# A change to a kernel

A Trainium2 kernel in Tile. Each change is traced through the code before it is run; then its result is given, and at the end why.

## The inputs

From the reference program:

~~~python
D_MODEL = 1024
BATCH = 1
SEQ = 512
DEPTH = 1
MEM_LEN = 256
HEAD_DIM = 64
ATTN_WIDTH = D_MODEL // 2
N_Q_HEADS = ATTN_WIDTH // HEAD_DIM
N_KV_HEADS = N_Q_HEADS // 4
Q_PER_KV = N_Q_HEADS // N_KV_HEADS
WINDOW = 128
BLOCK = 128
CONV_CH = D_MODEL // 4
CONV_WIDTH = 31
MEM_WIDTH = D_MODEL // 4
N_MEM_HEADS = MEM_WIDTH // HEAD_DIM
MIX_WIDTH = ATTN_WIDTH + CONV_CH + MEM_WIDTH
ROPE_THETA = 500000.0
ROPE_DIM = HEAD_DIM // 4
D_FF = 256 * math.ceil(8 * D_MODEL / 3 / 256)
EPS = 1e-6
Q_COLS = N_Q_HEADS * HEAD_DIM
KV_COLS = N_KV_HEADS * HEAD_DIM
GLU_COLS = 2 * CONV_CH
MQ_COLS = N_MEM_HEADS * HEAD_DIM
IN_COLS = Q_COLS + 2 * KV_COLS + GLU_COLS + MQ_COLS
SPLITS = [Q_COLS, Q_COLS + KV_COLS, Q_COLS + 2 * KV_COLS, Q_COLS + 2 * KV_COLS + GLU_COLS]
kernel_name = "hymba_conformer_swa_sink_memory_layer"
_drawn_inputs = setup_inputs
def setup_inputs(seed: int = 0) -> dict:
    key = jax.random.key(seed)
    ks = jax.random.split(key, 32)
    f32 = jnp.float32
    def w(k, shape, fan_in):
        return jax.random.normal(k, shape, f32) * (fan_in ** -0.5)
    def gain(k, shape):
        return 1.0 + 0.05 * jax.random.normal(k, shape, f32)
    L = DEPTH
    start = jax.random.randint(ks[2], (BATCH, 1), 0, 1024, dtype=jnp.int32)
    positions = start + jnp.arange(SEQ, dtype=jnp.int32)[None, :]
    return {
        "x": jax.random.normal(ks[0], (BATCH, SEQ, D_MODEL), f32),
        "mem": jax.random.normal(ks[1], (BATCH, MEM_LEN, D_MODEL), f32),
        "positions": positions,
        "g_ffn1": gain(ks[3], (L, D_MODEL)),
        "w_ffn1_gate": w(ks[4], (L, D_MODEL, D_FF), D_MODEL),
        "w_ffn1_up": w(ks[5], (L, D_MODEL, D_FF), D_MODEL),
        "w_ffn1_down": w(ks[6], (L, D_FF, D_MODEL), D_FF),
        "g_mix": gain(ks[7], (L, D_MODEL)),
        "w_in": w(ks[8], (L, D_MODEL, IN_COLS), D_MODEL),
        "g_q": gain(ks[9], (L, HEAD_DIM)),
        "g_k": gain(ks[10], (L, HEAD_DIM)),
        "sinks": 0.5 * jax.random.normal(ks[11], (L, N_Q_HEADS), f32),
        "w_dw": w(ks[12], (L, CONV_WIDTH, CONV_CH), CONV_WIDTH),
        "b_dw": 0.02 * jax.random.normal(ks[13], (L, CONV_CH), f32),
        "g_conv_ln": gain(ks[14], (L, CONV_CH)),
        "b_conv_ln": 0.02 * jax.random.normal(ks[15], (L, CONV_CH), f32),
        "g_mem": gain(ks[16], (L, D_MODEL)),
        "w_mem_kv": w(ks[17], (L, D_MODEL, 2 * MQ_COLS), D_MODEL),
        "g_mq": gain(ks[18], (L, HEAD_DIM)),
        "g_mk": gain(ks[19], (L, HEAD_DIM)),
        "w_out": w(ks[20], (L, MIX_WIDTH, D_MODEL), MIX_WIDTH),
        "g_ffn2": gain(ks[21], (L, D_MODEL)),
        "w_ffn2_gate": w(ks[22], (L, D_MODEL, D_FF), D_MODEL),
        "w_ffn2_up": w(ks[23], (L, D_MODEL, D_FF), D_MODEL),
        "w_ffn2_down": w(ks[24], (L, D_FF, D_MODEL), D_FF),
    }
def setup_inputs(seed=0):
    import zlib
    import numpy as np
    out = dict(_drawn_inputs(seed))
    spreads = {}
    factors = {'g_ffn1': 2.764,
     'g_mix': 3.065,
     'g_q': 8.0,
     'g_k': 8.0,
     'sinks': 200.0,
     'b_dw': 19.486,
     'g_conv_ln': 15.702,
     'b_conv_ln': 41.492,
     'g_mem': 8.0,
     'g_mq': 8.0,
     'g_mk': 8.0,
     'g_ffn2': 2.888}
    for name, (base, spread) in spreads.items():
        noise = np.random.default_rng([zlib.crc32(name.encode()), seed]).standard_normal(out[name].shape)
        drawn = base * np.exp(spread * noise) if base else spread * noise
        out[name] = __import__('jax').numpy.asarray(drawn.astype(out[name].dtype))
    for name, factor in factors.items():
        out[name] = (out[name] * factor).astype(out[name].dtype)
    return out
~~~

## The kernel

This version passes the check below. Parts that the changes do not touch are left out, as marked.

~~~python
import math
from contextlib import ExitStack
import numpy as np
import concourse.bass as bass
import concourse.tile as tile
from concourse import mybir
F32 = mybir.dt.float32
F32R = mybir.dt.float32r
BF16 = mybir.dt.bfloat16
I32 = mybir.dt.int32
AF = mybir.ActivationFunctionType
ALU = mybir.AluOpType
AX = mybir.AxisListType
P = 128
T = 512
KT = 8
NF = 22
NB = 4
ML = 256
HD = 64
# ... lines 21 to 23 left out
C_G1, C_GM, C_G2, C_GMEM = 0, 8, 16, 24
# ... lines 25 to 29 left out
C_N = C_INVF + 1
STARTS = [[0], [1], [2, 3], [4, 5], [6, 7]]
# ... lines 32 to 34 left out
scoresM10 turnM00 turnM01 softM10 c softM11 weightsM1 facK c valuesM0 normK turnV c ropeK c turnM10 turnM11
pS0 ropeS0 pS1 sumA valuesM1 facA ropeS1 c c pS2 c scoresS01 c scoresS00 softS00 softS01 c weightsS0 ropeS2
pS3 scoresS10 softS10 c scoresS11 sumB facB turnS00 turnS01 softS11 scoresS20 c weightsS1 c out0_01 c c c
valuesS0 turnS10 scoresS21 out1_01 softS20 out1_2 ropeS3 softS21 c c turnS11 weightsS2 valuesS1 scoresS30
turnS20 out0_2 scoresS31 softS31 turnS21 softS30 out2_0123 out1_3 weightsS3 c out0_3 valuesS2 out3_0123 c
ln_mean ln_square turnS30 ln_var out4_0123 c turnS31 out5_0123 valuesS3 ln_swish
# ... lines 41 to 83 stand in the diff
        self.nc.vector.tensor_tensor(lo[:, c], raw[:, c], hi[:, c].bitcast(F32), op=ALU.subtract)
    def next(self):
# ... lines 86 to 93 stand in the diff
    keep = ctx.enter_context(tc.tile_pool(name="keep", bufs=1))
    wpool = ctx.enter_context(tc.tile_pool(name="wpool", bufs=1))
    tmp = ctx.enter_context(tc.tile_pool(name="tmp", bufs=1))
    psum = ctx.enter_context(tc.tile_pool(name="psum", bufs=1, space=bass.MemoryType.PSUM))
    uid = [0]
    def nm(s):
        uid[0] += 1
        return f"{s}_{uid[0]}"
    def mm_bank():
        return psum.tile([P, T], F32, tag="mm", name=nm("mm"), bufs=4)
    def sc_bank():
        return psum.tile([P, T], F32, tag="sc", name=nm("sc"), bufs=2)
    def tp_bank():
        return psum.tile([P, T], F32, tag="tp", name=nm("tp"), bufs=2)
    def work():
# ... lines 109 to 150 stand in the diff
    wact = small(4)
    DVE.memset(wact, 0.0)
    ACT.activation(wact, wact, AF.Silu)
    wps = tp_bank()
    for i in range(N_WARM):
        PE.matmul(wps, warm[:, :P], warm, start=True, stop=True)
    W.split_to(2)
    for ks in STARTS:
        nc.sync.dma_start(x[:, ks[0] : ks[-1] + 1], a["xT"][:, ks[0] : ks[-1] + 1])
        for i in range(2):
# ... lines 161 to 167 stand in the diff
    DVE.memset(pair, 0.0)
    DVE.memset(pair[0:64, 0:1], 1.0)
    DVE.memset(pair[64:128, 1:2], 1.0)
    avg = keep.tile([P, P], F32, name="avg")
    DVE.memset(avg, 1.0 / 256.0)
    rb = keep.tile([P, T], F32, name="rb")
    rtok = keep.tile([P, NB], F32, name="rtok")
    rtok2 = keep.tile([P, NB], F32, name="rtok2")
    def rsqrt(out, v, shape):
        n = int(np.prod(shape[1:]))
        h = small(n)[:, :n]
        yy = small(n)[:, :n]
        if len(shape) == 3:
            h = h.rearrange("p (a b) -> p a b", b=shape[2])
            yy = yy.rearrange("p (a b) -> p a b", b=shape[2])
        DVE.tensor_scalar(out.bitcast(I32), v.bitcast(I32), -0.5, float(0x5F3759DF), op0=ALU.mult, op1=ALU.add)
        DVE.tensor_scalar(h, v, -0.5, None, op0=ALU.mult)
        for _ in range(3):
            DVE.tensor_tensor(yy, out, out, op=ALU.mult)
            DVE.tensor_tensor(yy, yy, h, op=ALU.mult)
            DVE.scalar_tensor_tensor(out, yy, 1.5, out, op0=ALU.add, op1=ALU.mult)
    def mm3(ps, wh, wl, ks, hi, lo, first, last, woff=0):
        for i, k in enumerate(ks):
            w = slice((k - woff) * P, (k - woff + 1) * P)
# ... lines 192 to 203 stand in the diff
        def add(self, d, on_pool=False):
            sq = work() if d else tmp.tile([P, T], F32, tag="sqsum", name=nm("sqsum"), bufs=1)
            if on_pool:
                POOL.tensor_tensor(sq, x[:, d], x[:, d], op=ALU.mult)
            else:
                ACT.activation(sq, x[:, d], AF.Square)
            if d == 0:
                self.sum = sq
            elif d < KT - 1:
                POOL.tensor_tensor(self.sum, self.sum, sq, op=ALU.add)
            else:
                DVE.tensor_tensor(self.sum, self.sum, sq, op=ALU.add)
        def stats(self):
            self.ps = tp_bank()
            for b in range(NB):
                PE.matmul(self.ps[:, b : b + 1], self.sum[:, b * P : (b + 1) * P], ones, start=True, stop=True)
            v = small(NB)
            DVE.tensor_scalar(v, self.ps[:, :NB], 1.0 / 1024.0, EPS, op0=ALU.mult, op1=ALU.add)
            rsqrt(rtok, v, (P, NB))
            self.bc = work()
            DVE.tensor_copy(
                self.bc.rearrange("p (b m) -> p b m", b=NB), rtok.unsqueeze(2).to_broadcast([P, NB, P])
            )
        def spread(self):
            ps = tp_bank()
            for b in range(NB):
# ... lines 230 to 297 stand in the diff
        scaled_split(ks[0], C_G1)
        for i in range(2):
            W.split_piece(i, slice(ks[0] * P, (ks[-1] + 1) * P))
        for k in ks[1:]:
            scaled_split(k, C_G1)
    W.split_to(3)
    for k in range(KT):
        norm.add(k, on_pool=k < 4)
    mk = keep.tile([P, 2, ML], F32, name="mk")
    mv = keep.tile([P, 2, ML], F32, name="mv")
    cosb = keep.tile([P, T], F32, name="cosb")
    sinb = keep.tile([P, T], F32, name="sinb")
# ... lines 310 to 331 stand in the diff
                    g = par[:, C_GMEM + k : C_GMEM + k + 1]
                    r = raw[:, r0 + j * ML : r0 + (j + 1) * ML]
                    s = slice(j * ML, (j + 1) * ML)
                    ACT.activation(hi[:, s], r, AF.Identity, scale=g)
                    DVE.scalar_tensor_tensor(lo[:, s], r, g, hi[:, s].bitcast(F32), op0=ALU.mult, op1=ALU.subtract)
# ... lines 337 to 343 stand in the diff
        def sums():
            tot = st["tot"]
            ssum = tp_bank()
            for b in range(2):
                for j in range(2):
                    PE.matmul(ssum[:, b : b + 1], tot[:, j * ML + b * P : j * ML + (b + 1) * P], ones, start=j == 0, stop=j == 1)
            v = small(2)
            DVE.tensor_scalar(v, ssum[:, :2], 1.0 / 1024.0, EPS, op0=ALU.mult, op1=ALU.add)
            rm = keep.tile([P, 2], F32, name="rm")
            rsqrt(rm, v, (P, 2))
            st.update(rm=rm)
        def part1():
            mh, ml, rm = st["mh"], st["ml"], st["rm"]
            hk = lambda k: mh[k // 2][:, (k % 2) * ML : (k % 2 + 1) * ML]
            lk = lambda k: ml[k // 2][:, (k % 2) * ML : (k % 2 + 1) * ML]
            kps = mm_bank()
            stat = tp_bank()
            for t in range(2):
                wh, wl = W.next()
                mm3(kps[:, t * ML : (t + 1) * ML], wh, wl, range(8), hk, lk, True, True)
            sq = work()
            ACT.activation(sq, kps, AF.Square)
            ACT.activation(mk.rearrange("p t m -> p (t m)"), kps, AF.Identity, scale=par[:, C_GMK : C_GMK + 1])
            vps = mm_bank()
            for c in range(2):
                wh, wl = W.next()
                st[f"v{c}"] = (wh, wl)
            for b in range(2):
                o = vps[:, b * ML : (b + 1) * ML]
                for c in range(2):
                    wh, wl = st[f"v{c}"]
# ... lines 375 to 383 left out
            for t in range(2):
                for b in range(2):
                    c = (t * 2 + b) * 2
                    PE.matmul(stat[:, c : c + 2], sq[:, t * ML + b * P : t * ML + (b + 1) * P], pair, start=True, stop=True)
# ... lines 388 to 390 left out
            v3 = v.rearrange("p (t bh) -> p t bh", t=2)
# ... lines 392 to 395 left out
            DVE.tensor_scalar(v, v, EPS, None, op0=ALU.add)
# ... lines 397 to 401 left out
            bc = work()
            DVE.tensor_copy(bc.rearrange("p (c m) -> p c m", c=8), f.unsqueeze(2).to_broadcast([P, 8, HD]))
            st["bc"] = bc
        def part2():
            ps = tp_bank()
            for i in range(4):
                s = slice(i * P, (i + 1) * P)
                PE.transpose(ps[:, s], st["bc"][:, s], ident)
# ... lines 410 to 419 stand in the diff
        A1, A2 = 6.25, 17.0 / 512.0
        rest = TWO_PI - A1 - A2
        q = 2.0 ** -22
        A3 = round(rest / q) * q
        A4 = rest - A3
        B1 = 6.28125
        rest = TWO_PI - B1
# ... lines 427 to 432 stand in the diff
        DVE.tensor_scalar(k1, ang, 1.0 / (TWO_PI * 4096.0), MAGIC, op0=ALU.mult, op1=ALU.add)
        DVE.tensor_scalar(k1, k1, MAGIC, 4096.0, op0=ALU.subtract, op1=ALU.mult)
        for c in (A1, A2, A3):
            DVE.scalar_tensor_tensor(ang, k1, -c, ang, op0=ALU.mult, op1=ALU.add)
        DVE.scalar_tensor_tensor(u, k1, -A4, ang, op0=ALU.mult, op1=ALU.add)
        DVE.tensor_scalar(k2, u, 1.0 / TWO_PI, MAGIC, op0=ALU.mult, op1=ALU.add)
        DVE.tensor_scalar(k2, k2, MAGIC, None, op0=ALU.subtract)
        for c in (B1, B2, B3):
            DVE.scalar_tensor_tensor(ang, k2, -c, ang, op0=ALU.mult, op1=ALU.add)
        DVE.scalar_tensor_tensor(ang, k1, -A4, ang, op0=ALU.mult, op1=ALU.add)
        DVE.tensor_scalar(ang, ang, 3.1415925, -3.1415925, op0=ALU.min, op1=ALU.max)
        ACT.activation(sinb, ang, AF.Sin)
        ACT.activation(k1, ang, AF.Abs)
# ... lines 446 to 468 stand in the diff
    par, ident, x, rb, rtok, rtok2 = (e[n] for n in ("par", "ident", "x", "rb", "rtok", "rtok2"))
    ones, pair, avg, mk, mv, cosb, sinb = (e[n] for n in ("ones", "pair", "avg", "mk", "mv", "cosb", "sinb"))
# ... lines 471 to 478 stand in the diff
    vtok = mix.tile([P, NB, P], F32, name="vtok")
    for i in range(2):
        POOL.memset(pad[:, i, 0:30], 0.0)
    def qtile():
        return mix.tile([P, T], F32, tag="q", name=nm("q"), bufs=4)
    def ptile():
        return mix.tile([P, 2, ML], F32, tag="p", name=nm("p"), bufs=8)
    def pttile():
        return mix.tile([P, T], F32, tag="pt", name=nm("pt"), bufs=8)
    def proj():
        wh, wl = W.next()
        ps = mm_bank()
        mm3(ps, wh, wl, range(8), xhk, xlk, True, True)
        return ps
    def glu(i, ps_a, ps_g):
        t = work()
        DVE.tensor_tensor(t, ps_g, rb, op=ALU.mult)
        ACT.activation(t, t, AF.Sigmoid)
        t2 = work()
        DVE.tensor_tensor(t2, ps_a, rb, op=ALU.mult)
        DVE.tensor_tensor(pad[:, i, 30 : 30 + T], t2, t, op=ALU.mult)
    def taps():
        w = lambda i, j: par[:, C_WDW + i * TAPS + j : C_WDW + i * TAPS + j + 1]
# ... lines 502 to 512 left out
        for _ in range(n):
# ... lines 514 to 517 left out
        ACT.activation(raw, ps, AF.Identity, scale=par[:, gcol : gcol + 1])
        return sq
    def head_sums(sqs):
        st = tp_bank()
# ... lines 522 to 547 left out
        POOL.tensor_tensor(s, s, sinb, op=ALU.mult)
        DVE.tensor_tensor(u, q, cosb, op=ALU.mult)
        DVE.tensor_tensor(q, u, s, op=ALU.add)
    class Attend:
        def __init__(self, q, fac, nfac, kt, vt, windowed, t):
            self.q, self.fac, self.nfac, self.kt, self.vt, self.win, self.t = q, fac, nfac, kt, vt, windowed, t
            self.p, self.pt, self.banks = {}, {}, {}
            self.den = mix.tile([P, NB * 2], F32, tag="den", name=nm("den"), bufs=3)
            self.neg = mix.tile([P, NB * 2], F32, tag="neg", name=nm("neg"), bufs=3)
        def cols(self, n):
            return slice(P, 2 * P) if self.win and n == 0 else slice(0, 2 * P)
        def scores(self, j):
# ... lines 560 to 563 left out
            for i in range(2):
                n = 2 * j + i
                c = self.cols(n)
                for h in range(2):
                    rows = slice(h * HD, (h + 1) * HD)
                    ks = slice((n - 1) * P + c.start, (n - 1) * P + c.stop) if self.win else slice(0, ML)
# ... lines 570 to 573 left out
        def soft(self, j):
# ... lines 575 to 585 left out
            for h in range(2):
                ps = self.banks[j][h].rearrange("p (n k) -> p n k", n=2)
# ... lines 588 to 615 left out
        def turn(self, h):
            if self.win:
                slots = [(0, 0), (1, 0), (1, 1), (2, 1), (2, 2), (3, 2), (3, 3)]
                groups = [slots[:4], slots[4:]]
            else:
                groups = [[(n, b) for n in range(NB)] for b in range(2)]
            for g in groups:
                ps = tp_bank()
# ... lines 624 to 628 left out
                ACT.copy(s[:, :w], ps[:, :w])
                for i, (n, b) in enumerate(g):
                    self.pt[h, n, b] = (s, i)
        def values(self, yt):
            ps = tp_bank()
            if self.win:
                for n in range(NB):
                    for b in ([n - 1, n] if n else [0]):
                        for h in range(2):
                            s, i = self.pt[h, n, b]
                            PE.matmul(
                                ps[h * HD : (h + 1) * HD, n * P : (n + 1) * P], self.vt[:, b, h * HD : (h + 1) * HD],
                                s[:, i * P : (i + 1) * P], start=b == max(n - 1, 0), stop=b == n, skip_group_check=True,
                            )
            else:
                for b in range(2):
                    for h in range(2):
                        hh = (2 * self.t + h) * HD
                        s, _ = self.pt[h, 0, b]
                        PE.matmul(
                            ps[h * HD : (h + 1) * HD, :], self.vt[:, b, hh : hh + HD], s,
                            start=b == 0, stop=b == 1, skip_group_check=True,
# ... lines 651 to 658 stand in the diff
    mm3(ps_g, *h_g, range(7), xhk, xlk, True, False)
    mm3(ps_a, *h_a, [7], xhk, xlk, False, True)
    mm3(ps_g, *h_g, [7], xhk, xlk, False, True)
    norm.stats()
    DVE.tensor_tensor(rtok2, rtok, rtok, op=ALU.mult)
    ps_a1 = proj()
    norm.spread()
# ... lines 666 to 669 left out
    def project(name):
        ps = proj()
        if name == "V":
            v["vraw"] = work()
            ACT.copy(v["vraw"], ps)
        elif name == "K":
            v["sqK"] = head_stats(ps, kT, C_GK)
        else:
            v[name] = qtile()
            v["sq" + name] = head_stats(ps, v[name], C_GMQ if name[0] == "M" else C_GQ)
    def sums(name, *tiles):
        v["st" + name] = head_sums([v["sq" + t] for t in tiles])
    def factors(name, *tiles):
# ... lines 683 to 687 left out
        for i, t in enumerate(tiles):
            c = slice(8 * i, 8 * i + 8)
# ... lines 690 to 694 left out
    def key_factor():
        kfac = mix.tile([P, 8], F32, name="kfac")
        head_factor(v["stK"], 1, kfac, 1.0)
        v["kbc"] = work()
        DVE.tensor_copy(v["kbc"].rearrange("p (c m) -> p c m", c=8), kfac.unsqueeze(2).to_broadcast([P, 8, HD]))
    def transposed(src):
        ps = tp_bank()
        for b in range(NB):
            s = slice(b * P, (b + 1) * P)
            PE.transpose(ps[:, s], src[:, s], ident)
        return ps
    def key_norm():
        DVE.tensor_tensor(kT, kT, transposed(v["kbc"]), op=ALU.mult)
    def value_turn():
        DVE.tensor_tensor(
# ... lines 710 to 717 stand in the diff
        if d not in wa:
            wa[d] = W.next()
            banks[d] = mm_bank() if d < 4 else sc_bank()
        mm3(banks[d], *wa[d], ks, yhk, ylk, ks[0] == 0, False)
    def ln_mean():
        pump(TAPS)
        both = work()
        DVE.tensor_tensor(both, conv[:, 0], conv[:, 1], op=ALU.add)
        mean = tp_bank()
        PE.matmul(mean, avg, both, start=True, stop=True)
        for i in range(2):
            DVE.tensor_tensor(conv[:, i], conv[:, i], mean, op=ALU.subtract)
    def ln_square():
        v["csq"] = []
        for i in range(2):
            s = work()
            ACT.activation(s, conv[:, i], AF.Square)
            v["csq"].append(s)
        DVE.tensor_tensor(s, v["csq"][0], s, op=ALU.add)
    def ln_var():
        vs = tp_bank()
        for b in range(NB):
            PE.matmul(vs[:, b : b + 1], v["csq"][1][:, b * P : (b + 1) * P], ones, start=True, stop=True)
# ... lines 741 to 746 left out
    def ln_swish():
        ps = transposed(v["lbc"])
# ... lines 749 to 774 left out
        for ks in ("01", "2", "3", "0123"):
# ... lines 776 to 786 left out
    for d in range(6):
        mm3(banks[d], *wc[d // 4], [6, 7], yhk, ylk, False, True, woff=6 - 2 * (d % 4))
        finish(d)
    for d in range(6, KT):
        banks[d] = mm_bank()
        mm3(banks[d], *W.next(), range(6), yhk, ylk, True, False)
        mm3(banks[d], *wc[1], [6, 7], yhk, ylk, False, True, woff=6 - 2 * (d % 4))
        finish(d)
    return nxt
def _gate_up(g, u):
    return np.ascontiguousarray(
        np.stack([w[0].reshape(KT, P, NF, P).transpose(2, 1, 0, 3) for w in (g, u)], axis=1)
    )
def _columns(w):
    k, n = w.shape
    return np.ascontiguousarray(w.reshape(k // P, P, n // P, P).transpose(2, 1, 0, 3))
def _head_pairs(w):
    return w.reshape(w.shape[0], 2, 4, HD).transpose(0, 2, 1, 3).reshape(w.shape[0], 512)
def _layout(i):
    i = {k: np.asarray(v) for k, v in i.items()}
    out = {}
    out["xT"] = np.ascontiguousarray(i["x"][0].T.reshape(KT, P, T).transpose(1, 0, 2))
    out["memT"] = np.ascontiguousarray(i["mem"][0].T.reshape(KT, P, ML).transpose(1, 0, 2))
# ... lines 810 to 817 stand in the diff
    tiles = {"K": k, "V": v}
    tiles.update({f"M{t}": mq[:, t * P : (t + 1) * P] for t in range(2)})
    tiles.update({f"S{t}": q[:, t * P : (t + 1) * P] for t in range(4)})
    cols = [u[:, 0:128], u[:, 256:384], u[:, 128:256], u[:, 384:512]] + [tiles[t] for t in TILES]
    out["win"] = _columns(np.concatenate(cols, axis=1))
    w = i["w_mem_kv"][0]
    out["wmk"] = _columns(w[:, :256])
    out["wmv"] = np.ascontiguousarray(w[:, 256:].reshape(KT, P, 256).transpose(1, 0, 2))
    w = i["w_out"][0]
    r = np.concatenate([w[768:], _head_pairs(w[:512].T).T, w[512:768]], axis=0)
    two = lambda m: np.ascontiguousarray(m.reshape(2, P, KT, P).transpose(1, 2, 0, 3))
    out["wout_a"] = _columns(r[:512, :768])
    out["wout_b"] = two(r[512:768])
    out["wout_c"] = two(r[768:])
    out["wout_z"] = _columns(r[:768, 768:])
    par = np.zeros((P, C_N), np.float32)
    for c, n in ((C_G1, "g_ffn1"), (C_GM, "g_mix"), (C_G2, "g_ffn2"), (C_GMEM, "g_mem")):
        par[:, c : c + KT] = i[n][0].reshape(KT, P).T
    for c, n in ((C_GQ, "g_q"), (C_GK, "g_k"), (C_GMQ, "g_mq"), (C_GMK, "g_mk")):
        par[:, c] = np.tile(i[n][0], 2)
    for c, n in ((C_BDW, "b_dw"), (C_GLN, "g_conv_ln"), (C_BLN, "b_conv_ln")):
        par[:, c : c + 2] = i[n][0].reshape(2, P).T
    wd = i["w_dw"][0]
# ... lines 841 to 866 left out
~~~

## The check

Each version is built for the chip and then run in the instruction-level simulator with its race detector on. The run must end, and the outputs must be finite and agree with the reference within bounds. A version can fail by a data race, a semaphore race, a deadlock, NaN or inf, wrong values, a read of memory that it has not written, or a refusal by the build. The simulator fills memory that was never written with NaN and refuses most reads of bytes that still belong to an earlier tile. Tile gives a tile its slot at its first write; tiles of one tag take their slots in the order in which the code first writes them, while other ready work may be reordered; a deadlock over slots is found when the kernel is built.

## Change 1, to the kernel above

~~~diff
--- before.py
+++ after.py
@@ -41,43 +41,79 @@
 """.split()
 TILES = [s[1:] for s in ORDER if s[0] == "p"]
 ON_DVE = [(0,), (1, 3), (1, 3), (2, 3), (1, 3), (1, 3)]
-DOWN_CUTS = [(0, 8), (8, 16), (16, 22)]
+ROUNDS = [(0, 4), (4, 8), (8, 12), (12, 16), (16, 20), (20, 22)]
+N_DIRECT = 3
+N_ACT = 20
+SUM_BUFS = 3
+MEM_F = 18
+B_Q1, B_Q2, B_T3, B_T4, B_21, B_22, B_11 = range(7)
 class Weights:
-    def __init__(self, nc, pool, chunks, dma_ahead, conv_ahead, bufs):
-        self.nc, self.pool, self.chunks = nc, pool, chunks
+    def __init__(self, nc, pool, dma_ahead, conv_ahead, bufs):
+        self.nc, self.pool = nc, pool
         self.dma_ahead, self.conv_ahead, self.bufs = dma_ahead, conv_ahead, bufs
-        self.raw, self.split, self.piece = {}, {}, {}
+        self.loads, self.items = [], []
+        self.raw, self.after, self.split, self.piece = {}, {}, {}, {}
+        self.sums = {}
+        self.extra = None
         self.by_hand = 2
         self.loaded = self.done = self.at = 0
+    def add(self, ap):
+        self.loads.append(ap)
+        i = len(self.loads) - 1
+        self.items.append((i, ap.shape[1], "w", lambda: self.raw[i]))
+    def add_pair(self, gate, up):
+        self.loads += [gate, up]
+        i = len(self.loads) - 2
+        self.after[i + 1] = lambda: self.make_sums(i)
+        self.items.append((i, 1024, "w", lambda: self.raw[i]))
+        self.items.append((i + 1, 1024, "w", lambda: self.sums[i][0]))
+        self.items.append((i + 1, 1024, "w", lambda: self.sums[i][1]))
+        self.items.append((i + 1, 512, "v", lambda: self.raw[i + 1][:, 512:]))
+    def make_sums(self, i):
+        nc = self.nc
+        g, u = self.raw[i], self.raw[i + 1]
+        s12 = self.extra.tile([P, 1024], F32, tag="sum", name=f"s12_{i}", bufs=SUM_BUFS)
+        s43 = self.extra.tile([P, 1024], F32, tag="sum", name=f"s43_{i}", bufs=SUM_BUFS)
+        l, r = slice(0, 512), slice(512, 1024)
+        nc.vector.tensor_tensor(s12[:, l], u[:, l], u[:, r], op=ALU.add)
+        nc.vector.tensor_tensor(s12[:, r], g[:, l], s12[:, l], op=ALU.add)
+        nc.vector.tensor_tensor(s43[:, l], g[:, r], s12[:, r], op=ALU.add)
+        nc.gpsimd.tensor_tensor(s43[:, r], g[:, l], u[:, l], op=ALU.add)
+        self.sums[i] = (s12, s43)
     def load_to(self, n):
-        while self.loaded < min(n, len(self.chunks)):
+        while self.loaded < min(n, len(self.loads)):
             i = self.loaded
-            ap = self.chunks[i]
-            cols = ap.shape[1]
+            ap = self.loads[i]
             raw = self.pool.tile([P, 1024], F32, tag="wraw", name=f"wraw{i}", bufs=self.bufs[0])
-            self.raw[i] = (raw, cols)
+            self.raw[i] = raw
             if i >= self.by_hand:
-                self.nc.sync.dma_start(raw[:, :cols], ap)
+                self.nc.sync.dma_start(raw[:, : ap.shape[1]], ap)
             self.loaded += 1
     def split_to(self, n):
         nc = self.nc
-        while self.done < min(n, len(self.chunks)):
+        while self.done < min(n, len(self.items)):
             i = self.done
-            self.load_to(i + 1)
-            raw, cols = self.raw.pop(i)
-            hi = self.pool.tile([P, 1024], F32R, tag="whi", name=f"whi{i}", bufs=self.bufs[1])
-            lo = self.pool.tile([P, 1024], F32R, tag="wlo", name=f"wlo{i}", bufs=self.bufs[2])
+            need, cols, tag, src = self.items[i]
+            self.load_to(need + 1)
+            if need in self.after:
+                self.after.pop(need)()
+            pool = self.pool if tag == "w" else self.extra
+            width = 1024 if tag == "w" else 512
+            bufs = self.bufs[1:] if tag == "w" else (1, 1)
+            hi = pool.tile([P, width], F32R, tag=tag + "hi", name=f"{tag}hi{i}", bufs=bufs[0])
+            lo = pool.tile([P, width], F32R, tag=tag + "lo", name=f"{tag}lo{i}", bufs=bufs[1])
             if i < self.by_hand:
-                self.piece[i] = (raw, hi, lo)
+                self.piece[i] = (src(), hi, lo)
             else:
+                raw = src()
                 nc.scalar.copy(hi[:, :cols], raw[:, :cols])
                 nc.vector.tensor_tensor(lo[:, :cols], raw[:, :cols], hi[:, :cols].bitcast(F32), op=ALU.subtract)
-            self.split[i] = (hi, lo, cols)
+            self.split[i] = (hi, lo)
             self.done += 1
             if i >= self.by_hand:
-                self.load_to(i + 1 + self.dma_ahead)
+                self.load_to(need + 1 + self.dma_ahead)
     def load_piece(self, i, c):
-        self.nc.sync.dma_start(self.piece[i][0][:, c], self.chunks[i][:, c])
+        self.nc.sync.dma_start(self.piece[i][0][:, c], self.loads[i][:, c])
     def split_piece(self, i, c):
         raw, hi, lo = self.piece[i]
         self.nc.scalar.copy(hi[:, c], raw[:, c])
@@ -86,8 +122,14 @@
         i = self.at
         self.at += 1
         self.split_to(i + 1 + self.conv_ahead)
-        hi, lo, cols = self.split.pop(i)
-        return hi, lo
+        return self.split.pop(i)
+def per_load(r):
+    return 8 // (ROUNDS[r][1] - ROUNDS[r][0])
+def groups(r, i, n):
+    if r < 0:
+        return range(0)
+    m = KT // per_load(r)
+    return range(i * m // n, (i + 1) * m // n)
 def layer(tc, ctx, a):
     nc = tc.nc
     PE, ACT, DVE, POOL = nc.tensor, nc.scalar, nc.vector, nc.gpsimd
@@ -109,42 +151,44 @@
         return tmp.tile([P, T], F32, tag="t", name=nm("t"), bufs=5)
     def small(n):
         return tmp.tile([P, n], F32, tag=f"s{n}", name=nm("s"), bufs=6)
-    chunks = []
-    wgu1 = a["wgu1"]
-    wgu2 = a["wgu2"]
-    def gu(w, f, j):
-        return w[f, j].rearrange("p k m -> p (k m)")
-    for f in range(NF):
-        for j in range(2):
-            chunks.append(gu(wgu1, f, j))
-        if f == 7:
-            for t in range(2):
-                chunks.append(a["wmk"][t].rearrange("p k m -> p (k m)"))
-            for c in range(2):
-                chunks.append(a["wmv"][:, 4 * c : 4 * c + 4].rearrange("p k m -> p (k m)"))
-    for d in range(KT):
-        for lo, hi in DOWN_CUTS:
-            chunks.append(a["wd1"][d, :, lo:hi].rearrange("p k m -> p (k m)"))
+    W = Weights(nc, wpool, dma_ahead=3, conv_ahead=2, bufs=(4, 3, 3))
+    def flat(w):
+        return w.rearrange("p k m -> p (k m)")
+    def ffn_weights(n, memory):
+        gu, down = a[f"wgu{n}"], {}
+        for r, (lo, hi) in enumerate(ROUNDS):
+            for f in range(lo, hi):
+                if f < N_DIRECT:
+                    W.add(flat(gu[f, 0]))
+                    W.add(flat(gu[f, 1]))
+                else:
+                    W.add_pair(flat(gu[f, 0]), flat(gu[f, 1]))
+                if memory and f == MEM_F:
+                    for t in range(2):
+                        W.add(flat(a["wmk"][t]))
+                    for c in range(2):
+                        W.add(flat(a["wmv"][:, 4 * c : 4 * c + 4]))
+                for g in groups(r - 1, f - lo, hi - lo):
+                    W.add(a[f"wd{n}_{r - 1}"][g])
+        for g in groups(len(ROUNDS) - 1, 0, 1):
+            W.add(a[f"wd{n}_{len(ROUNDS) - 1}"][g])
+    ffn_weights(1, True)
     for t in range(12):
-        chunks.append(a["win"][t].rearrange("p k m -> p (k m)"))
+        W.add(flat(a["win"][t]))
     for d in range(6):
-        chunks.append(a["wout_a"][d].rearrange("p k m -> p (k m)"))
+        W.add(flat(a["wout_a"][d]))
     for n, lo, hi in (("b", 0, 4), ("b", 4, 6), ("c", 0, 4), ("c", 4, 8)):
-        chunks.append(a["wout_" + n][:, lo:hi].rearrange("p d k m -> p (d k m)"))
+        W.add(a["wout_" + n][:, lo:hi].rearrange("p d k m -> p (d k m)"))
     for d in range(6, KT):
-        chunks.append(a["wout_z"][d - 6].rearrange("p k m -> p (k m)"))
-    for f in range(NF):
-        for j in range(2):
-            chunks.append(gu(wgu2, f, j))
-    for d in range(KT):
-        for lo, hi in DOWN_CUTS:
-            chunks.append(a["wd2"][d, :, lo:hi].rearrange("p k m -> p (k m)"))
-    W = Weights(nc, wpool, chunks, dma_ahead=3, conv_ahead=1, bufs=(4, 3, 3))
+        W.add(flat(a["wout_z"][d - 6]))
+    ffn_weights(2, False)
     par = keep.tile([P, C_N], F32, name="par")
     ident = keep.tile([P, P], F32, name="ident")
     x = keep.tile([P, KT, T], F32, name="x")
-    xh = keep.tile([P, KT, T], F32R, name="xh")
-    xl = keep.tile([P, KT, T], F32R, name="xl")
+    act = ctx.enter_context(tc.tile_pool(name="act", bufs=1))
+    xh, xl = {}, {}
+    def atile(name, dtype=F32R):
+        return act.tile([P, T], dtype, tag="h", name=nm(name), bufs=N_ACT)
     nc.scalar.dma_start(par, a["par"])
     warm = tmp.tile([P, T], BF16, tag="t", name="warm", bufs=5)
     DVE.memset(warm, 0.0)
@@ -161,7 +205,6 @@
             W.load_piece(i, slice(ks[0] * P, (ks[-1] + 1) * P))
     W.load_to(4)
     nc.scalar.dma_start(ident, a["ident"])
-    posi = keep.tile([P, T], I32, name="posi")
     ones = keep.tile([P, 1], F32, name="ones")
     DVE.memset(ones, 1.0)
     pair = keep.tile([P, 2], F32, name="pair")
@@ -192,12 +235,13 @@
             PE.matmul(ps, wh[:, w], hi(k), start=first and i == 0, stop=False)
             PE.matmul(ps, wh[:, w], lo(k), start=False, stop=False)
             PE.matmul(ps, wl[:, w], hi(k), start=False, stop=last and i == len(ks) - 1)
-    xhk = lambda k: xh[:, k]
-    xlk = lambda k: xl[:, k]
+    xhk = lambda k: xh[k]
+    xlk = lambda k: xl[k]
     def scaled_split(d, gcol):
         g = par[:, gcol + d : gcol + d + 1]
-        ACT.activation(xh[:, d], x[:, d], AF.Identity, scale=g)
-        DVE.scalar_tensor_tensor(xl[:, d], x[:, d], g, xh[:, d].bitcast(F32), op0=ALU.mult, op1=ALU.subtract)
+        xh[d], xl[d] = atile("xh"), atile("xl")
+        ACT.activation(xh[d], x[:, d], AF.Identity, scale=g)
+        DVE.scalar_tensor_tensor(xl[d], x[:, d], g, xh[d].bitcast(F32), op0=ALU.mult, op1=ALU.subtract)
     class Norm:
         def __init__(self):
             self.sum = None
@@ -230,68 +274,136 @@
                 s = slice(b * P, (b + 1) * P)
                 PE.transpose(ps[:, s], self.bc[:, s], ident)
             DVE.tensor_copy(rb, ps)
-    def ffn(hpool, norm, first, late, hooks, next_gain, last):
+    def ffn(pool, norm, first, gain, hooks, next_gain, last):
         h_hi = [None] * NF
         h_lo = [None] * NF
+        W.extra = pool
+        bh, bl = {}, {}
+        def hidden(f, t):
+            h_hi[f], h_lo[f] = atile("hh"), atile("hl")
+            ACT.copy(h_hi[f], t)
+            DVE.tensor_tensor(h_lo[f], t, h_hi[f].bitcast(F32), op=ALU.subtract)
         def evac(f, g, u):
             t1 = work()
             DVE.tensor_tensor(t1, g, rb, op=ALU.mult)
             ACT.activation(t1, t1, AF.Silu)
             t2 = work()
-            DVE.tensor_tensor(t2, u, t1, op=ALU.mult)
-            h_hi[f] = hpool.tile([P, T], F32R, tag="h", name=nm("hh"), bufs=2 * NF)
-            h_lo[f] = hpool.tile([P, T], F32R, tag="h", name=nm("hl"), bufs=2 * NF)
-            ACT.copy(h_hi[f], t2)
-            DVE.tensor_tensor(h_lo[f], t2, h_hi[f].bitcast(F32), op=ALU.subtract)
-        held = None
-        for f in range(NF):
-            g, u = (sc_bank(), sc_bank()) if f % 3 == 2 else (mm_bank(), mm_bank())
-            gh, gl = W.next()
-            if f == 0:
-                uh, ul = W.next()
-                for ks in first:
-                    mm3(g, gh, gl, ks, xhk, xlk, ks[0] == 0, ks[-1] == 7)
-                    mm3(u, uh, ul, ks, xhk, xlk, ks[0] == 0, ks[-1] == 7)
-                if not late:
-                    norm.stats()
-                held = (g, u)
-                continue
-            mm3(g, gh, gl, range(8), xhk, xlk, True, True)
-            if f == 1:
-                if late:
-                    norm.stats()
+            DVE.tensor_tensor(t2, u, rb, op=ALU.mult)
+            DVE.tensor_tensor(t2, t2, t1, op=ALU.mult)
+            hidden(f, t2)
+        def blocks(k):
+            raw = pool.tile([P, 4, 256], F32, tag="sum", name=nm("braw"), bufs=SUM_BUFS)
+            made = pool.tile([P, 4, 256], F32, tag="sum", name=nm("bmade"), bufs=SUM_BUFS)
+            flat_raw = raw.rearrange("p a b -> p (a b)")
+            for i, d in enumerate((k + 4, k)):
+                DVE.scalar_tensor_tensor(
+                    flat_raw[:, i * T : (i + 1) * T], x[:, d], par[:, gain + d : gain + d + 1], rb, op0=ALU.mult, op1=ALU.mult
+                )
+            b21, b22, b11, b12 = (raw[:, i] for i in range(4))
+            POOL.tensor_tensor(made[:, B_T3], b22, b12, op=ALU.subtract)
+            POOL.tensor_tensor(made[:, B_Q1], b11, b12, op=ALU.subtract)
+            DVE.scalar_tensor_tensor(made[:, B_Q2], made[:, B_T3], -1.0, b11, op0=ALU.mult, op1=ALU.subtract)
+            POOL.tensor_tensor(made[:, B_T4], b21, made[:, B_Q2], op=ALU.add)
+            bh[k] = pool.tile([P, 7, 256], F32R, tag="bh", name=nm("bh"), bufs=4)
+            bl[k] = pool.tile([P, 7, 256], F32R, tag="bl", name=nm("bl"), bufs=4)
+            for part, src in ((slice(4, 7), raw[:, 0:3]), (slice(0, 4), made)):
+                ACT.copy(bh[k][:, part], src)
+                DVE.tensor_tensor(bl[k][:, part], src, bh[k][:, part].bitcast(F32), op=ALU.subtract)
+        def product(ps, w, woff, block, first):
+            wh, wl = w
+            for k in range(4):
+                c = slice(woff + k * P, woff + (k + 1) * P)
+                one, end = first and k == 0, k == 3
+                PE.matmul(ps, wh[:, c], bh[k][:, block], start=one, stop=False, skip_group_check=not first)
+                PE.matmul(ps, wh[:, c], bl[k][:, block], start=False, stop=False, skip_group_check=not first)
+                PE.matmul(ps, wl[:, c], bh[k][:, block], start=False, stop=end, skip_group_check=not first)
+        def kept(src, scale=1.0):
+            s = pool.tile([P, 256], F32, tag="kept", name=nm("kept"), bufs=6)
+            ACT.activation(s, src, AF.Copy, scale=scale)
+            return s
+        def fast(f):
+            l, r = slice(0, 256), slice(256, 512)
+            b, e = mm_bank()[:, l], mm_bank()[:, l]
+            d, c = sc_bank()[:, l], sc_bank()[:, l]
+            g, u = work(), work()
+            w0 = W.next()
+            product(b, w0, 0, B_11, True)
+            s1 = kept(b)
+            w1 = W.next()
+            product(e, w1, 0, B_Q1, True)
+            s5 = kept(e, -1.0)
+            product(d, w0, 512, B_21, True)
+            DVE.tensor_tensor(g[:, l], d, s1, op=ALU.add)
+            product(b, w1, 512, B_Q2, False)
+            s2 = kept(b)
+            w2 = W.next()
+            product(e, w2, 0, B_22, False)
+            DVE.tensor_tensor(g[:, r], e, s2, op=ALU.add)
+            ACT.activation(g, g, AF.Silu)
+            w3 = W.next()
+            product(c, w3, 0, B_T4, True)
+            s4 = kept(c)
+            product(b, w2, 512, B_T3, False)
+            DVE.tensor_tensor(u[:, l], s4, b, op=ALU.subtract)
+            DVE.tensor_tensor(u[:, r], s5, b, op=ALU.subtract)
+            DVE.tensor_tensor(u, u, g, op=ALU.mult)
+            hidden(f, u)
+        def down(r, gs, nxt):
+            lo, hi = ROUNDS[r]
+            end = r == len(ROUNDS) - 1
+            for g in gs:
+                wh, wl = W.next()
+                for j in range(per_load(r)):
+                    d = g * per_load(r) + j
+                    cut = last and end and d == KT - 1
+                    for t0, t1 in [(0, T // 2), (T // 2, T)] if cut else [(0, T)]:
+                        ps = mm_bank()[:, : t1 - t0]
+                        mm3(
+                            ps, wh, wl, range(lo, hi), lambda k: h_hi[k][:, t0:t1], lambda k: h_lo[k][:, t0:t1],
+                            True, True, woff=lo - j * (hi - lo),
+                        )
+                        xd = x[:, d, t0:t1]
+                        o = work()[:, : t1 - t0] if last and end else xd
+                        DVE.scalar_tensor_tensor(o, ps, 0.5, xd, op0=ALU.mult, op1=ALU.add)
+                        if last and end:
+                            nc.sync.dma_start(a["out"][d, :, t0:t1], o)
+                    if end and not last:
+                        nxt.add(d)
+                        scaled_split(d, next_gain)
+        held = []
+        nxt = Norm()
+        for r, (lo, hi) in enumerate(ROUNDS):
+            for f in range(lo, hi):
+                if f >= N_DIRECT:
+                    fast(f)
                 else:
-                    norm.spread()
-                    evac(0, *held)
-            uh, ul = W.next()
-            mm3(u, uh, ul, range(8), xhk, xlk, True, True)
-            if f == 1 and late:
-                norm.spread()
-                evac(0, *held)
-            evac(f, g, u)
-            for hook in hooks.get(f, ()):
-                hook()
-        nxt = Norm()
-        for d in range(KT):
-            cuts = [W.next() for _ in DOWN_CUTS] if last and d == KT - 1 else None
-            for t0, t1 in [(0, T)] if cuts is None else [(0, T // 2), (T // 2, T)]:
-                ps = mm_bank()[:, : t1 - t0]
-                for c, (lo, hi) in enumerate(DOWN_CUTS):
-                    wh, wl = W.next() if cuts is None else cuts[c]
-                    mm3(
-                        ps, wh, wl, range(lo, hi), lambda k: h_hi[k][:, t0:t1], lambda k: h_lo[k][:, t0:t1],
-                        lo == 0, hi == NF, woff=lo,
-                    )
-                o = work()[:, : t1 - t0]
-                xd = x[:, d, t0:t1]
-                DVE.scalar_tensor_tensor(o, ps, 0.5, rb[:, t0:t1], op0=ALU.mult, op1=ALU.mult)
-                if not last:
-                    DVE.tensor_tensor(xd, o, xd, op=ALU.add)
-                    nxt.add(d)
-                    scaled_split(d, next_gain)
-                else:
-                    DVE.tensor_tensor(o, o, xd, op=ALU.add)
-                    nc.sync.dma_start(a["out"][d, :, t0:t1], o)
+                    g, u = (sc_bank(), sc_bank()) if f % 3 == 2 else (mm_bank(), mm_bank())
+                    gh, gl = W.next()
+                    if f == 0:
+                        uh, ul = W.next()
+                        for ks in first:
+                            mm3(g, gh, gl, ks, xhk, xlk, ks[0] == 0, ks[-1] == 7)
+                            mm3(u, uh, ul, ks, xhk, xlk, ks[0] == 0, ks[-1] == 7)
+                        norm.stats()
+                        held.append((g, u))
+                    else:
+                        mm3(g, gh, gl, range(8), xhk, xlk, True, True)
+                        if f == 1:
+                            norm.spread()
+                            blocks(0)
+                            evac(0, *held.pop())
+                            blocks(1)
+                        uh, ul = W.next()
+                        mm3(u, uh, ul, range(8), xhk, xlk, True, True)
+                        if f == 1:
+                            blocks(2)
+                        evac(f, g, u)
+                        if f == 1:
+                            blocks(3)
+                for hook in hooks.get(f, ()):
+                    hook()
+                down(r - 1, groups(r - 1, f - lo, hi - lo), nxt)
+        down(len(ROUNDS) - 1, groups(len(ROUNDS) - 1, 0, 1), nxt)
         return nxt
     norm = Norm()
     for ks in STARTS:
@@ -310,22 +422,21 @@
     maskb = keep.tile([P, 2, T], BF16, name="maskb")
     identb = keep.tile([P, P], BF16, name="identb")
     nsink = keep.tile([P, 8], F32, name="nsink")
-    def memory(hpool):
+    def memory():
         st = {}
         def part0():
             mh, ml, raws = [], [], []
-            for c in range(2):
-                raw = wpool.tile([P, 1024], F32, tag="wraw", name=nm("mraw"), bufs=4)
-                nc.scalar.dma_start(raw, a["memT"][:, 4 * c : 4 * c + 4].rearrange("p k m -> p (k m)"))
+            for c in range(4):
+                raw = atile("mraw", F32)
+                nc.scalar.dma_start(raw, a["memT"][:, 2 * c : 2 * c + 2].rearrange("p k m -> p (k m)"))
                 raws.append(raw)
             st.update(mh=mh, ml=ml, raws=raws)
         def piece(c):
                 mh, ml = st["mh"], st["ml"]
-                raw = st["raws"][c // 2]
-                hi = hpool.tile([P, T], F32R, tag="h", name=nm("mh"), bufs=2 * NF)
-                lo = hpool.tile([P, T], F32R, tag="h", name=nm("ml"), bufs=2 * NF)
+                raw = st["raws"][c]
+                hi, lo = atile("mh"), atile("ml")
                 sq = work()
-                r0 = (c % 2) * T
+                r0 = 0
                 ACT.activation(sq, raw[:, r0 : r0 + T], AF.Square)
                 for j in range(2):
                     k = 2 * c + j
@@ -337,7 +448,7 @@
                 mh.append(hi)
                 ml.append(lo)
                 if c == 0:
-                    st["tot"] = keep.tile([P, T], F32, name="mtot")
+                    st["tot"] = tmp.tile([P, T], F32, tag="sqsum", name="mtot", bufs=1)
                     POOL.tensor_copy(st["tot"], sq)
                 else:
                     POOL.tensor_tensor(st["tot"], st["tot"], sq, op=ALU.add)
@@ -410,10 +521,6 @@
             m = mk.rearrange("p t m -> p (t m)")
             DVE.tensor_tensor(m, m, ps, op=ALU.mult)
         return part0, piece, sums, part1, part2
-    maskf = keep.tile([P, 256], F32, name="maskf")
-    def late_inputs():
-        nc.scalar.dma_start(posi, a["pos"])
-        nc.scalar.dma_start(maskf[:, :256], a["mask"])
     def rotary():
         MAGIC = 12582912.0
         TWO_PI = 2.0 * math.pi
@@ -427,6 +534,8 @@
         q = 2.0 ** -21
         B2 = round(rest / q) * q
         B3 = rest - B2
+        posi = tmp.tile([P, T], I32, tag="t", name="posi", bufs=5)
+        nc.scalar.dma_start(posi, a["pos"])
         ang, k1, u, k2 = work(), work(), work(), work()
         DVE.tensor_copy(ang, posi)
         DVE.tensor_scalar(ang, ang, par[:, C_INVF : C_INVF + 1], None, op0=ALU.mult)
@@ -446,23 +555,23 @@
         DVE.tensor_scalar(k1, k1, -1.0, math.pi / 2, op0=ALU.mult, op1=ALU.add)
         ACT.activation(cosb, k1, AF.Sin)
     def consts():
-        pc = maskf[:, :256]
+        pc = work()[:, :256]
+        nc.scalar.dma_start(pc, a["mask"])
         DVE.tensor_copy(maskb[:, :, 0:256], pc.unsqueeze(1).to_broadcast([P, 2, 256]))
         DVE.tensor_copy(maskb[:, :, 256:512], pc.unsqueeze(1).to_broadcast([P, 2, 256]))
         DVE.memset(maskb[:, 0, 0:128], -1e30)
         DVE.tensor_copy(identb, ident)
         DVE.tensor_scalar(nsink, par[:, C_SINK : C_SINK + 8], -1.0, None, op0=ALU.mult)
-    with tc.tile_pool(name="h1", bufs=1) as hpool:
-        p0, piece, sums, p1, p2 = memory(hpool)
-        hooks = {1: [p0, late_inputs], 6: [sums], 7: [p1], 8: [p2], 10: [rotary], 11: [consts]}
-        for c in range(4):
-            hooks.setdefault(2 + c, []).append(lambda c=c: piece(c))
-        norm = ffn(hpool, norm, STARTS, True, hooks, C_GM, False)
+    p0, piece, sums, p1, p2 = memory()
+    hooks = {5: [rotary], 6: [consts], 15: [p0], 16: [lambda: piece(0), lambda: piece(1)]}
+    hooks[17] = [lambda: piece(2), lambda: piece(3), sums]
+    hooks[MEM_F], hooks[MEM_F + 1] = [p1], [p2]
+    with tc.tile_pool(name="fast1", bufs=1) as pool:
+        norm = ffn(pool, norm, STARTS, C_G1, hooks, C_GM, False)
     with tc.tile_pool(name="mix", bufs=1) as mix:
-        if True:
-            norm = mixing(tc, nc, a, mix, W, norm, locals())
-    with tc.tile_pool(name="h2", bufs=1) as hpool:
-        ffn(hpool, norm, [[0, 1, 2, 3, 4, 5, 6], [7]], False, {}, None, True)
+        norm = mixing(tc, nc, a, mix, W, norm, locals())
+    with tc.tile_pool(name="fast2", bufs=1) as pool:
+        ffn(pool, norm, [[0, 1, 2, 3, 4, 5, 6], [7]], C_G2, {}, None, True)
 def mixing(tc, nc, a, mix, W, norm, e):
     PE, ACT, DVE, POOL = nc.tensor, nc.scalar, nc.vector, nc.gpsimd
     mm_bank, sc_bank, tp_bank, work, small = (e[n] for n in ("mm_bank", "sc_bank", "tp_bank", "work", "small"))
@@ -471,8 +580,10 @@
     maskb, identb, nsink = (e[n] for n in ("maskb", "identb", "nsink"))
     mm3, xhk, xlk, rsqrt, nm = (e[n] for n in ("mm3", "xhk", "xlk", "rsqrt", "nm"))
     scaled_split, Norm = e["scaled_split"], e["Norm"]
-    yh = mix.tile([P, KT, T], F32R, name="yh")
-    yl = mix.tile([P, KT, T], F32R, name="yl")
+    atile = e["atile"]
+    spare = (N_ACT - 2 * KT) // 2
+    yh = [atile("yh") if k < spare else mix.tile([P, T], F32R, name=f"yh{k}") for k in range(KT)]
+    yl = [atile("yl") if k < spare else mix.tile([P, T], F32R, name=f"yl{k}") for k in range(KT)]
     pad = mix.tile([P, 2, T + 32], F32, name="pad")
     conv = mix.tile([P, 2, T], F32, name="conv")
     kT = mix.tile([P, T], F32, name="kT")
@@ -651,8 +762,8 @@
                         )
             put_y(yt, ps)
     def put_y(i, src):
-        ACT.copy(yh[:, i], src)
-        DVE.tensor_tensor(yl[:, i], src, yh[:, i].bitcast(F32), op=ALU.subtract)
+        ACT.copy(yh[i], src)
+        DVE.tensor_tensor(yl[i], src, yh[i].bitcast(F32), op=ALU.subtract)
     h_a, h_g = W.next(), W.next()
     ps_a, ps_g = mm_bank(), mm_bank()
     mm3(ps_a, *h_a, range(7), xhk, xlk, True, False)
@@ -710,8 +821,8 @@
             vtok, transposed(v["vraw"]).rearrange("p (b m) -> p b m", b=NB),
             rtok.unsqueeze(2).to_broadcast([P, NB, P]), op=ALU.mult,
         )
-    yhk = lambda k: yh[:, k]
-    ylk = lambda k: yl[:, k]
+    yhk = lambda k: yh[k]
+    ylk = lambda k: yl[k]
     nxt = Norm()
     wa, banks = {}, {}
     def out_a(d, *ks):
@@ -810,8 +921,12 @@
     out["pos"] = np.ascontiguousarray(np.broadcast_to(i["positions"][0][None, :], (P, T)))
     out["wgu1"] = _gate_up(i["w_ffn1_gate"], i["w_ffn1_up"])
     out["wgu2"] = _gate_up(i["w_ffn2_gate"], i["w_ffn2_up"])
-    out["wd1"] = _columns(i["w_ffn1_down"][0])
-    out["wd2"] = _columns(i["w_ffn2_down"][0])
+    for n in (1, 2):
+        for r, (lo, hi) in enumerate(ROUNDS):
+            w = _columns(i[f"w_ffn{n}_down"][0][lo * P : hi * P])
+            m = per_load(r)
+            w = w.reshape(KT // m, m, P, (hi - lo) * P).transpose(0, 2, 1, 3)
+            out[f"wd{n}_{r}"] = np.ascontiguousarray(w.reshape(KT // m, P, -1))
     w = i["w_in"][0]
     q, k, v, u, mq = np.split(w, [512, 640, 768, 1280], axis=1)
     q = _head_pairs(q)
~~~

### Trace

1. Hunks in order.
- Constants: `ROUNDS`, `N_DIRECT = 3`, `N_ACT = 20`, `SUM_BUFS = 3`, `MEM_F = 18`, block indices.
- `Weights`: loads separated from items; `make_sums` writes tag `sum`; new tags `vhi`/`vlo`; `whi`/`wlo` stay at 3 slots and `wraw` at 4.
- `layer`: new load order, and `atile`, one tag `h` of 20 slots, each [128, 512] of 4 bytes.
- `scaled_split`: per-k `xh[d]`, `xl[d]` from tag `h`.
- `ffn`: `hidden`, `blocks`, `product`, `fast`, `down`; PSUM tags `mm` (4) and `sc` (2).
- `memory`: four raws and eight split tiles, all from tag `h`; `mtot` on `sqsum`.
- `rotary`, `consts`: inputs land in `work()` slots.
- Hooks: `p0` after f=15, pieces after 16 and 17, `p1` after 18, `p2` after 19.
- `mixing`: `yh`/`yl` become lists, two k's of each from tag `h`. `_layout`: `wd{n}_{r}`.

2. Item order. Items 0 to 5 are the direct f=0..2. Pair f=3 gives items 6 to 9. `W.next()` for item 5 runs `split_to(8)`, which reaches item 7 and calls `make_sums` while f=2 is in work. Is `W.extra` set by then? `W.extra = pool` is the third line of `ffn`, so yes. `fast` calls `next` four times: gate, s12, s43, up's right half. That matches `add_pair`.

3. Tag `sum`, three slots. `blocks(0..3)` all come in f=1, two tiles each, released after the four copies and subtracts. The next pair's s12 takes the third slot, and its s43 takes a slot once the older s12 is converted. Those conversions precede it in item order, so nothing circular appears.

4. Load widths. For r=0..4 `per_load` is 2, so four loads of 2*4*128 = 1024 columns. For r=5 it is 4, so two loads of 4*2*128 = 1024. `woff=lo - j * (hi - lo)` puts j=1, k=lo at column 512 (r=0..4) or 256 (r=5). The layout's transpose to (groups, P, m, columns) agrees.

5. PSUM in `fast`. Bank `b` gets B_11 with start, is read by `kept`, then takes B_Q2 with `start=False`. The written bits of its 256 columns remain set, so it adds, as the Trainium skill's PSUM page describes. A later `start` in another bank cannot clear them. The reads at each stage depend on the writes through the tile, and Tile orders them. `DVE.tensor_tensor(g[:, l], d, s1, ...)` has one PSUM input; so do the others. The POOL operands in `blocks` and `make_sums` are SBUF. The first uses of `e` and `c` also have start.

6. Is SBUF overrun? fast1: sum 12288, v 4096, bh and bl 57344, kept 6144, in all 79872 bytes. wpool 40960, act 40960. The large printed keep tiles come to about 30 KB, tmp to about 12.3 KB plus small tags. That is roughly 206000 against about 212992 usable, and the unseen `C_N` and small tags are small. The sum leaves several KiB, so space is unlikely to refuse it.

7. Tag `h` at the start. `xh`/`xl` hold 16 slots. `hidden(0)` and `hidden(1)` take 4, reaching 20. `hidden(2)` needs two more; its writes follow f=2's matmuls, the last readers of `xh`/`xl`, so those 16 slots are released first. `blocks` reads `x`, not `xh`. This closes.

8. Tag `h` in a middle round without memory. Round r-1 holds 4*2 = 8 and round r grows to 8, so 16 at most. `down(r - 1, ...)` reads `range(lo, hi)` of the whole earlier round in each group, with `groups(3, i, 4) = range(i, i + 1)`: one group per f. So a round's eight tiles live until the last f of the following round.

9. Tag `h` with memory. After `hidden(15)`: rounds 2 and 3 hold 16. `p0` adds 4 raws: 20, exactly full. Then `down(2, [3])` frees round 2: 12 remain (8 of f=12..15, 4 raws).
- `hidden(16)`: 14. Piece 0 adds 2: 16, raw 0 released: 15. Piece 1: 17, raw 1 released: 16.
- `hidden(17)`: 18. Piece 2 adds 2: 20, raw 2 released: 19.
- Piece 3: `hi` makes 20. `lo` needs a 21st slot, while raw 3 is still read by the very `scalar_tensor_tensor` that writes `lo`.

10. Could another holder be released first? The holders are hidden 12..15 (8), hidden 16 and 17 (4), mh/ml of pieces 0 to 2 (6), piece 3's `hi`, and raw 3: 20. Hidden 12..15 wait for `down(3, [3])`, called after f=19. Hidden 16 and 17 wait for round 5's `down(4, ...)`. The mh/ml tiles wait for `part1`, whose `mm3(..., range(8), hk, lk, ...)` reads `lk(6)` and `lk(7)`, the missing `lo`.

11. Could the scheduler run `down(3, [2])` and `down(3, [3])` early and free eight slots? Their weights come after the four memory loads in item order. `whi` has three slots: wmk0 and wmk1 are held until their matmuls with `lk(6)`, `lk(7)`, which need the missing tile. The first wmv chunk takes the third slot; the second gets none. The first wmv chunk could at most be finished against k=0..3, which are present. That would let the second chunk in, but its k=4..7 matmuls also need `lk(6)`, `lk(7)`. Then wmk0, wmk1 and wmv1 hold all three slots, and no weight of `down(3, [2])` can be written. The cycle is closed on every order.

12. The same count without piece detail: by `hidden(18)`, which precedes `p1`, 8 + 6 + 8 = 22 tiles are wanted from 20 slots. So even a luckier release of raw 3 would not help.

13. Remaining places. `mtot` on the single `sqsum` slot lies between the first norm's stats and `nxt.add(0)`, so it is free in time. `posi` and the mask are written by DMA before their readers. In `mixing`, 16 + 4 = 20 `h` tiles fit once the ffn has drained. The up path now multiplies by `rb`, matching the removal of `rb` from the down step.

14. Weighing: the 21st slot of tag `h` at piece 3 is wanted on every schedule and its release depends on its own write. No earlier fault was found. The forecast is a slot deadlock, found when the kernel is built.

Verdict before the run: it deadlocks (chance of passing: 4 in 100).

### Result

The version deadlocked.

~~~text
DeadlockException: Deadlock detected!
Tile ml_292_3036 (needed by I-3040, InstTensorScalarPtr from kernel.py::447) is waiting for a slot of tag 'h' of pool 'act' (bufs=20); all of that tag's slots are held by hh_206_2155, hh_220_2323, hh_234_2491, hh_248_2659, hh_266_2835, hh_286_3022, hl_207_2156, hl_221_2324, hl_235_2492, hl_249_2660, hl_267_2836, hl_287_3023, mh_268_2839, mh_271_2849, mh_288_3026, mh_291_3035, ml_269_2840, ml_272_2850, ml_289_3027, mraw_253_2669.
Tile whi87_3265 (needed by I-3267, InstTensorCopy from kernel.py::109) is waiting for a slot of tag 'whi' of pool 'wpool' (bufs=3); all of that tag's slots are held by whi84_3174, whi85_3194, whi86_3235.
Tile wraw60_3309 (needed by I-3310, InstDMACopy from kernel.py::90) is waiting for a slot of tag 'wraw' of pool 'wpool' (bufs=4); all of that tag's slots are held by wraw55_3178, wraw56_3198, wraw57_3239, wraw59_3303.
If the tiles on a line above must be live at the same time, raise bufs= for their tag or give some of them another tag.
  line 977, in kernel: with tile.TileContext(nc) as tc, ExitStack() as ctx:
~~~

## Trying a fix

Steps 9 to 12 found it: tag 'h' (bufs=20) is held by 12 `hh`/`hl`, 7 `mh`/`ml` and `mraw_253_2669`, so `ml_292_3036` waits; `whi87_3265` and `wraw60_3309` wait behind it. Finishing memory one f earlier avoids step 12's 22 and costs no SBUF.

~~~diff
--- before.py
+++ after.py
@@ -46,5 +46,5 @@
 N_ACT = 20
 SUM_BUFS = 3
-MEM_F = 18
+MEM_F = 17
 B_Q1, B_Q2, B_T3, B_T4, B_21, B_22, B_11 = range(7)
 class Weights:
@@ -564,6 +564,6 @@
         DVE.tensor_scalar(nsink, par[:, C_SINK : C_SINK + 8], -1.0, None, op0=ALU.mult)
     p0, piece, sums, p1, p2 = memory()
-    hooks = {5: [rotary], 6: [consts], 15: [p0], 16: [lambda: piece(0), lambda: piece(1)]}
-    hooks[17] = [lambda: piece(2), lambda: piece(3), sums]
+    hooks = {5: [rotary], 6: [consts], 15: [p0]}
+    hooks[16] = [lambda c=c: piece(c) for c in range(4)] + [sums]
     hooks[MEM_F], hooks[MEM_F + 1] = [p1], [p2]
     with tc.tile_pool(name="fast1", bufs=1) as pool:
~~~

After `hidden(16)` 10 hidden tiles and 4 raws hold 14 slots. The pieces peak at 16, 17, 18 and 19 and leave 18. `hidden(17)` makes exactly 20, then `p1` frees 8 before `hidden(18)`. `MEM_F` moves the weights with `p1`, so item order still matches. SBUF is unchanged. The count has no slack but closes; the main doubt is a second fault, in unseen lines, that the build never reached. Chance of passing: 77 in 100.

The patched version passed the check.

The run confirms that the slot deadlock is gone and that no second fault showed in the check; the patched version was not run on a chip. The patch cures the fault: the live tiles fit the 20 slots of tag `h`, and the SBUF doubt is settled. It gives up the spread of the pieces over f=16 and f=17. `MEM_F = 17` and the moved hooks ran together, so neither is proven alone.

## Why change 1 failed

A tile's first write needs a free slot of its tag, and a slot is freed only when its holder's last use is done; if the last use of every holder needs the waiting tile, directly or through other waits, no order helps. The rule comes from the message and the stated slot discipline, the counts from the code. Before the change the raws sat in `wraw` slots, shared with the weight loads, and the `mh`/`ml` tiles sat in a tag of `2 * NF` = 44, so neither could fill the other's slots.

On a chip. The build stops while the instructions are being ordered, so no program exists and nothing reaches a chip.

The trace in hindsight. The forecast was right and the cause is the real one. Steps 9 and 10 decided it. Step 12's 22 is right as a count in code order, but its conclusion that an earlier release of raw 3 would not help is unproved. With every piece written, `p1` does not depend on hidden(18) and ready work may be reordered, so hidden(18) could wait for the eight slots that `p1` frees. No run shows that `MEM_F` had to move; moving it makes the tiles fit in code order too.

Step 11 is false in "Then wmk0, wmk1 and wmv1 hold all three slots": by item count whi84 to whi86 are wmk0, wmk1 and the first wmv chunk, and the second, whi87, is the one waiting. The first chunk is read again for b=1, and its release was a guess beside left-out lines. The conclusion survives.

Step 6's total was rough, with `C_N` unseen; the patched version, with the same pools and sizes, settles space. Its pass also settles the checker's view of steps 2 to 5, 7 and 13.

To carry over. When tiles of different lifetimes are merged into one tag with fixed slots, count the live tiles at each first write, temporary inputs included. Check also whether the work that would free a slot needs weights queued behind the blocked work.
